# A change to a kernel

A Trainium2 kernel in raw Bass. Each change is traced through the code before it is run; then its result is given, and at the end why.

## The inputs

From the reference program:

~~~python
D_MODEL = 1024
BATCH = 1
SEQ = 512
DEPTH = 1
MEM_LEN = 256
ATTN_HEADS = 16
ATTN_KV_HEADS = 4
HEAD_DIM = 64
WINDOW = 128
BLOCK = 128
SSD_EXPAND = 2
D_INNER = SSD_EXPAND * D_MODEL
SSD_HEAD_DIM = 64
SSD_HEADS = D_INNER // SSD_HEAD_DIM
SSD_GROUPS = 8
D_STATE = 128
CONV_K = 5
CHUNK = 128
X_HEADS = 4
X_HEAD_DIM = 128
D_FF = 4 * D_MODEL
EPS = 1e-6
Q_W = ATTN_HEADS * HEAD_DIM
KV_W = ATTN_KV_HEADS * HEAD_DIM
BC_W = SSD_GROUPS * D_STATE
XBC_W = D_INNER + 2 * BC_W
DT_W = 2 * SSD_HEADS
GATE_W = 2 * D_MODEL
OFF_K = Q_W
OFF_V = OFF_K + KV_W
OFF_Z = OFF_V + KV_W
OFF_XBC = OFF_Z + D_INNER
OFF_DT = OFF_XBC + XBC_W
OFF_GATE = OFF_DT + DT_W
D_IN_PROJ = OFF_GATE + GATE_W
CHUNK_2 = 64
ROPE_THETA = 10000.0
A_HEADS = 8
A_DK = 64
A_DV = 64
CONV_K_2 = 4
B_HEADS = 8
B_KV_HEADS = 2
B_HD = 64
IDX_HEADS = 8
IDX_HD = 64
TOPK_MAX = 256
N_GROUPS = 4
EXPERTS_PER_GROUP = 4
N_EXPERTS = N_GROUPS * EXPERTS_PER_GROUP
TOPK_IN_GROUP = 2
D_EXPERT = 256
A_QK_W = A_HEADS * A_DK
def setup_inputs(seed=0):
    out = dict(first_inputs(seed))
    for name, value in second_inputs(seed + 1).items():
        if name != "x":
            out[name + "_2"] = value
    return out
def setup_inputs(seed=0):
    import zlib
    import numpy as np
    out = dict(_drawn_inputs(seed))
    spreads = {}
    factors = {'attn_sink': 7.432,
     'conv_b': 2.708,
     'd_skip': 3.666,
     'norm_cross': 5.583,
     'norm_mem': 5.48,
     'b_gate_2': 5.098,
     'a_norm_g_2': 3.445,
     'b_router_group_2': 27.217,
     'b_router_expert_2': 12.046,
     'final_norm_g_2': 8.0,
     'norm_ffn': 3.907,
     'norm2_g_2': 3.138}
    for name, (base, spread) in spreads.items():
        noise = np.random.default_rng([zlib.crc32(name.encode()), seed]).standard_normal(out[name].shape)
        drawn = base * np.exp(spread * noise) if base else spread * noise
        out[name] = jnp.asarray(drawn.astype(out[name].dtype))
    for name, factor in factors.items():
        out[name] = (out[name] * factor).astype(out[name].dtype)
    return out
~~~

## The kernel

This version passes the check below. Parts that the changes do not touch are left out, as marked.

~~~python
from contextlib import ExitStack
import numpy as np
import concourse.bass as bass
from concourse import mybir
ALU = mybir.AluOpType
ACT = mybir.ActivationFunctionType
F32 = mybir.dt.float32
I32 = mybir.dt.int32
F32R = mybir.dt.float32r
AX = mybir.AxisListType
P = 128
T = 512
NT = T // P
D = 1024
DC = D // P
# ... lines 16 to 22 left out
GH = SSD_HEADS // GROUPS
# ... lines 24 to 37 left out
EXPERTS, EG, DE = 16, 4, 256
# ... lines 39 to 46 left out
class Pair:
    def __init__(self, tensor):
        self.hi, self.lo = tensor[:, 0], tensor[:, 1]
    def shaped(self, chunks, n):
        part = Pair.__new__(Pair)
        part.hi, part.lo = (t.rearrange("p a b -> p (a b)")[:, 0:chunks * n].rearrange("p (a b) -> p a b", a=chunks)
                            for t in (self.hi, self.lo))
        return part
class Core:
    def __init__(self, nc, ctx):
        self.nc, self.ctx = nc, ctx
        self.ps = ctx.enter_context(nc.psum_tensor("ps", [P, 8, BANK], F32))
        self.ring = ctx.enter_context(nc.sbuf_tensor("ring", [P, 2, 4096], F32))
        self.ring_rounded = nc.alloc_sbuf_tensor_at("ring_rounded", [P, 2, 4096], F32R, offset=nc.sbuf_base - 4 * 8192)
        self.arena_size = 44800
        self.arena = ctx.enter_context(nc.sbuf_tensor("arena", [P, self.arena_size], F32))
# ... lines 63 to 99 left out
        for at in (hi_at, lo_at):
# ... lines 101 to 133 left out
    def __init__(self, kind, weights, act, kc, cols, slots, store, on="act", nt=T, needs=False, source=None,
                 follow=None, with_last=False, fresh=None, then=None, early=False):
        self.kind, self.weights, self.act, self.kc, self.cols = kind, weights, act, kc, cols
# ... lines 137 to 144 left out
        self.sem, self.base = sem, base
    def at(self, n):
        return self.sem, self.base + n
class Beside:
    def __init__(self, steps, costs=None, at=None, **engines):
        self.steps, self.engines, self.at = steps, engines, at
# ... lines 151 to 163 left out
class Project:
    SLOT = 2048
    RAW = 4
    def __init__(self, core, jobs, repeat=1, start=None, params=None, lead=None, beside=None, between_loads=None,
                 banks=4, rests="dve"):
        self.BANKS, self.rests = banks, rests
        self.core, self.repeat, self.pair, self.start = core, repeat, core.weights, start
# ... lines 171 to 176 left out
        chunks = follows = 0
# ... lines 178 to 197 left out
        self.count, self.chunks, self.follows = count, chunks, follows
# ... lines 199 to 223 left out
    def raw(self, k):
        par = k % self.RAW
        half = self.core.ring[:, par // 2, :]
        return half[:, (par % 2) * self.SLOT:(par % 2 + 1) * self.SLOT]
    def sync(self, sp):
        core = self.core
# ... lines 230 to 262 left out
        core, n = self.core, self.width(k)
# ... lines 264 to 266 left out
    def split_lo(self, eng, k, r):
        core, n = self.core, self.width(k)
        eng.wait_ge(core.hi_made, self.slot0 + k + 1 + r * self.n)
        eng.tensor_tensor(self.pair.lo[:, self.home(k), 0:n], self.raw(k)[:, 0:n],
                          self.pair.hi[:, self.home(k), 0:n].bitcast(F32), ALU.subtract).then_inc(core.split, 1)
# ... lines 272 to 278 left out
    def start_hi(self, act):
        if self.start:
            pair, source, kc, gain = self.start
            for c in range(kc):
                act.activation(pair.hi[:, c, :], source[:, c, :], ACT.Copy, scale=gain[:, c:c + 1]).then_inc(self.core.pair_hi, 1)
    def start_lo(self, dve):
        if self.start:
            pair, source, kc, gain = self.start
# ... lines 287 to 298 left out
    def source_lo(self, dve, k, r):
        if k < self.n and self.plan[k]["source"]:
            step = self.plan[k]
            j = step["j"]
            for c in range(j.kc):
                dve.wait_ge(self.core.pair_hi, self.chunk0 + step["chunks"] + c + 1 + r * self.chunks)
                dve.tensor_tensor(j.act.lo[:, c, 0:j.nt], j.source[:, c, 0:j.nt],
                                  j.act.hi[:, c, 0:j.nt].bitcast(F32), ALU.subtract).then_inc(self.core.pair_made, 1)
    def multiply(self, pe, k, r):
        core, nc = self.core, self.core.nc
# ... lines 309 to 315 left out
        for u in range(j.per_slot):
# ... lines 317 to 328 left out
            for c in range(j.kc):
                if step["source"] and u == 0:
                    pe.wait_ge(core.pair_made, self.chunk0 + step["chunks"] + c + 1 + r * self.chunks)
# ... lines 332 to 347 left out
        core, step = self.core, self.plan[k]
# ... lines 349 to 426 left out
class NormedPair:
    def __init__(self, core, src, gain, root, whole, pair, may_write):
        self.core, self.src, self.gain, self.root, self.whole, self.pair = core, src, gain, root, whole, pair
# ... lines 430 to 435 left out
    def scalar(self, act, c):
        if 0 <= c < DC:
            if c == 0:
                act.wait_ge(*self.may_write)
            act.wait_ge(self.core.scaled, self.scaled0 + c + 1)
            act.activation(self.pair.hi[:, c, :], self.whole[:, c, :], ACT.Copy).then_inc(self.core.pair_hi, 1)
    def vector(self, dve, c):
        if 0 <= c < DC:
            dve.scalar_tensor_tensor(out=self.whole[:, c, :], in0=self.src[:, c, :], scalar=self.gain[:, c:c + 1],
                                     in1=self.root.scale, op0=ALU.mult, op1=ALU.mult).then_inc(self.core.scaled, 1)
        if 1 <= c <= DC:
            dve.wait_ge(self.core.pair_hi, self.chunk0 + c)
            dve.tensor_tensor(self.pair.lo[:, c - 1, :], self.whole[:, c - 1, :], self.pair.hi[:, c - 1, :].bitcast(F32),
                              ALU.subtract).then_inc(self.core.pair_made, 1)
class TokenScale:
    def __init__(self, core, src, sq, scale, diag, small):
        self.core, self.src, self.sq, self.scale, self.diag, self.small = core, src, sq, scale, diag, small
# ... lines 453 to 461 left out
        core = self.core
# ... lines 463 to 475 left out
    def vector(self, dve):
        core = self.core
# ... lines 478 to 480 left out
        dve.tensor_scalar(v, core.ps[:, 4, 0:NT], 1.0 / D, EPS, ALU.mult, ALU.add).then_inc(var_ready, 1)
# ... lines 482 to 488 left out
class TokenScaleOfTwo:
    def __init__(self, core, src, sq, moving, scale, diag, one, both, small):
        self.core, self.src, self.sq, self.moving, self.scale, self.diag = core, src, sq, moving, scale, diag
        self.one, self.both, self.small = one, both, small
        self.n_squares, self.n_summed, self.n_var, self.n_root = core.norm_counts(DC, 2, 3, 2)
    def scalar(self, act):
# ... lines 495 to 498 left out
        for n, root in enumerate((self.one, r)):
            act.wait_ge(var_ready, self.n_var + n + 1)
            act.activation(root, v, ACT.Sqrt).then_inc(root_ready, 1)
    def tensor(self, pe, step):
        core = self.core
# ... lines 504 to 516 left out
    def vector(self, dve):
        core = self.core
# ... lines 519 to 522 left out
        dve.tensor_scalar(v, sums[:, :, 0], 1.0 / D, EPS, ALU.mult, ALU.add).then_inc(var_ready, 1)
# ... lines 524 to 527 left out
        dve.scalar_tensor_tensor(out=a, in0=sums[:, :, 1], scalar=1.0 / D, in1=a, op0=ALU.mult, op1=ALU.mult)
# ... lines 529 to 534 left out
        dve.tensor_tensor(self.diag, core.ident.unsqueeze(1).to_broadcast([P, NT, P]),
# ... lines 536 to 550 left out
def mixer_kernel(nc, IN, out, debug):
    with ExitStack() as ctx:
        core = Core(nc, ctx)
        ps = core.ps
        sem = core.semaphore
        core.norm_sems = [core.semaphore(n) for n in ("squares_ready", "squares_summed", "variance_ready", "root_ready")]
# ... lines 557 to 563 stand in the diff
        PROWS = 3
        rows = core.take(PROWS, P)
        cols = core.take(PROWS * P)
        col = {}
        pieces, at = [], 0
        for name, n in (("norm_mix", 8), ("norm_cross", 8), ("norm_mem", 8), ("norm_ffn", 8), ("norm_final", 8),
# ... lines 570 to 585 left out
        core.top = -(-core.top // 8) * 8
# ... lines 587 to 596 left out
        def stage_load():
            mark = core.top
            xt = core.take(NT, D)
# ... lines 600 to 643 left out
        def turn(src, dst, chunks, nt=T):
# ... lines 645 to 710 left out
        def stage_attention():
# ... lines 712 to 723 left out
            S, PR, PT = 6, 3, 3
# ... lines 725 to 732 left out
            def k_store(eng, i, u, acc, r):
                if u == 0:
                    eng.wait_ge(s_dist, 1)
                for half in range(2):
                    for copy in range(2):
                        ins = eng.tensor_tensor(keys[64 * copy:64 * copy + 64, 2 * u + half, copy, :],
# ... lines 739 to 944 left out
        def stages_ssd(attnT, gate_a):
# ... lines 946 to 979 left out
            def decay_vector(dve, step):
# ... lines 981 to 986 left out
                if step == 1:
# ... lines 988 to 991 left out
                    for d in range(2):
                        for c in range(NT):
                            ins = dve.scalar_tensor_tensor(out=a[:, d, c, :], in0=dt[:, d, c, :], scalar=-1.0,
                                                           in1=alog[:, d, :], op0=ALU.mult, op1=ALU.mult)
                    ins.then_inc(s_a_ready, 1)
# ... lines 997 to 1043 left out
            PAD = TAPS // 2
            up = core.take(4, T + 2 * PAD)
# ... lines 1046 to 1084 left out
            w_hi, w_split = (sem(f"ssd_{n}_then_expert_{later[n]}") for n in ("weights_hi_made", "weights_split"))
# ... lines 1086 to 1140 left out
            def ssd_tensor(pe):
                def features(g, n):
                    bank = BANKS_X[n]
                    pe.wait_ge(w_split, g * 5 + (n + 1))
# ... lines 1145 to 1179 left out
                def front(g, turn_last):
# ... lines 1181 to 1188 left out
                    pe.wait_ge(w_split, g * 5 + 5)
# ... lines 1190 to 1209 left out
                def back(g, between):
# ... lines 1211 to 1243 left out
            def ssd_scalar(act):
# ... lines 1245 to 1257 left out
                def copy_up(g, n):
                    act.wait_ge(u_ready, g * 4 + (n + 1))
                    after(act, conv_ready, g * 4)
                    act.activation(up[:, ORDER[n], PAD:PAD + T], ps[:, BANKS_X[n], :], ACT.Copy).then_inc(u_copied, 1)
# ... lines 1262 to 1277 left out
                def silu_z(g):
                    for t in range(NT):
                        act.wait_ge(z_ready, g * 4 + (t // 2 * 2 + 2))
                        act.activation(zt[:, t, :], ps[:, 4 + t // 2, t % 2 * GW:(t % 2 + 1) * GW],
                                       ACT.Silu).then_inc(z_stored, 1)
# ... lines 1283 to 1291 left out
                def back(g, between, early):
# ... lines 1293 to 1301 left out
                def root(g):
# ... lines 1303 to 1347 left out
            def ssd_vector(dve):
                def weights_lo(g, n):
                    src, hi, lo = weights_of(n)
                    dve.wait_ge(w_hi, g * 5 + (n + 1))
                    dve.tensor_tensor(lo, src, hi.bitcast(F32), ALU.subtract).then_inc(w_split, 1)
# ... lines 1353 to 1355 left out
                def conv(g, n):
# ... lines 1357 to 1360 left out
                    for k in range(1, TAPS):
                        dve.drain()
                        ins = dve.scalar_tensor_tensor(out=cv[:, j, :], in0=up[:, j, k:k + T],
# ... lines 1364 to 1366 left out
                def masks(g):
                    dve.wait_ge(cb_ready, g + 1)
                    for d, mask in enumerate((LE, GE)):
                        ins = dve.tensor_tensor(cb[:, d], ps[:, 3, :].rearrange("p (c n) -> p c n", c=NT),
# ... lines 1371 to 1398 left out
                def back(g, between):
# ... lines 1400 to 1426 left out
                def norm(g):
# ... lines 1428 to 1431 left out
                    for c in range(NT):
                        ins = dve.tensor_scalar(y[:, c, :], y[:, c, :], rr[:, c:c + 1], None, ALU.mult)
# ... lines 1434 to 1457 left out
            def ssd_pool(gp):
                def steps(g, n):
# ... lines 1460 to 1462 left out
                    for part, out in ((a_parts.lo, am[n % 2].lo), (a_parts.hi, am[n % 2].hi)):
                        table = part[:, 0, :].bitcast(F32).rearrange("p (d c h) -> p d c h", d=2, c=NT)
                        ins = gp.tensor_tensor(out.rearrange("p a (r l) -> p (a r) l", r=GH),
# ... lines 1466 to 1469 left out
                def weighted(g, n, t):
                    for c in range(NT):
                        ins = gp.tensor_tensor(heads(xw[:, n, c, :]), heads(xt[:, c, :]), per_head(t, g, n % 2, c), ALU.mult)
                    ins.then_inc(xw_ready, 1)
                def group(g):
# ... lines 1475 to 1484 left out
                    for c in range(NT):
                        ins = gp.tensor_tensor(heads(xd[:, c, :]), heads(xt[:, c, :]),
# ... lines 1487 to 1592 left out
        def stages_cross(memT):
# ... lines 1594 to 1603 left out
            normed = sem("cross_probs_normed")
# ... lines 1605 to 1610 left out
            root = TokenScale(core, xT, sq, *scale_buffers())
# ... lines 1612 to 1693 left out
        def stages_ffn():
            mark = core.top
            up = core.take(4, T)
            upT, hP = core.take_pair(DC, T), core.take_pair(DC, T)
            root = TokenScale(core, xT, hT, *scale_buffers())
# ... lines 1699 to 1728 left out
        def stages_second():
# ... lines 1730 to 1754 left out
            PAD = TAPS_2 - 1
            CV = 8
            up = core.take(12, T + PAD)
# ... lines 1758 to 1792 left out
            roots = TokenScaleOfTwo(core, xT, core.take(DC, T), one_and_gain, core.take(T), core.take(NT, P), final_root,
# ... lines 1794 to 1839 left out
            normed = NormedPair(core, xT, two_gains, roots, hT, hP, (s_x_parked, 32))
# ... lines 1841 to 1862 left out
            def conv_vector(dve, n):
# ... lines 1864 to 1871 left out
                if 2 <= n < 14:
                    c = n - 2
                    dve.wait_ge(s_tap, c + 1)
                    for k in range(1, TAPS_2):
                        ins = dve.scalar_tensor_tensor(out=cv[:, c % CV, :], in0=up[:, c, k:k + T],
# ... lines 1877 to 2023 left out
            LEVELS = 7
# ... lines 2025 to 2134 left out
            def probs_scalar(act, b):
                if b < NB:
# ... lines 2137 to 2141 left out
                    for i, h in enumerate(hs):
                        ins = act.activation(pr[:, b % 3, i * n:(i + 1) * n], s[:, b % 3, i * n:(i + 1) * n], ACT.Exp,
                                             bias=shift[:, t, h:h + 1], accum_out=total[:, t, h:h + 1])
                    ins.then_inc(probs_ready, 1)
# ... lines 2146 to 2153 left out
            def index_tensor(pe, step):
                kind, n, h = table[step] if step < len(table) else (None, 0, 0)
# ... lines 2156 to 2181 left out
            def index_scalar(act, step):
                kind, n, h = table[step] if step < len(table) else (None, 0, 0)
                if kind == "turn":
# ... lines 2185 to 2188 left out
                    if c in (4, 5, 10):
                        dst = ikF if c == 10 else kF[:, c - 4]
                        act.activation(dst[0:64, 0, :], src[0:64, :], ACT.Copy)
                        ins = act.activation(dst[64:128, 1, :], src[64:128, :], ACT.Copy)
                    else:
                        ins = act.activation(qF[:, c, :] if c < 4 else iqF[:, c - 6, :], src, ACT.Copy)
                    ins.then_inc(s_copied2, 1)
# ... lines 2196 to 2210 left out
            def index_vector(dve, step):
                kind, t, h = table[step - 1] if step else (None, 0, 0)
# ... lines 2213 to 2239 left out
                kind, n, h = table[step] if step < len(table) else (None, 0, 0)
# ... lines 2241 to 2372 left out
            S = core.take(4, P)
# ... lines 2374 to 2384 left out
            LAST = LEVELS - 1
# ... lines 2386 to 2395 left out
            def delta_pool(gp):
# ... lines 2397 to 2405 left out
                for c in range(NT):
                    if c + 1 < NT:
                        step_sizes(2 * c + 2)
                    for l in range(1, LEVELS):
                        for h in range(2):
# ... lines 2411 to 2414 left out
                            elif c:
                                gp.wait_ge(y_made, level_count(c - 1, LAST, h))
# ... lines 2417 to 2424 left out
            def delta_tensor(pe):
# ... lines 2426 to 2454 left out
                def level_y(c, l, h):
# ... lines 2456 to 2458 left out
                    else:
                        pe.wait_ge(x_start, 2 * c + h + 1)
                        if c:
                            pe.wait_ge(x_up, level_count(c - 1, LAST, h))
# ... lines 2463 to 2482 left out
                def uw(c):
                    pe.wait_ge(x_up, level_count(c, LAST, 1))
# ... lines 2485 to 2554 left out
            def delta_scalar(act):
# ... lines 2556 to 2562 left out
                def copy_turned(c):
                    for h in range(2):
                        act.wait_ge(n_turned, 2 * c + h + 1)
                        if c >= 2:
                            act.wait_ge(lmasked, level_count(c - 2, LAST, h))
# ... lines 2568 to 2573 left out
                for c in range(NT):
                    for l in range(1, LEVELS):
                        for h in range(2):
# ... lines 2577 to 2579 left out
                            elif c:
                                act.wait_ge(z_made, level_count(c - 1, LAST, h))
# ... lines 2582 to 2600 left out
            def delta_vector(dve):
# ... lines 2602 to 2617 left out
                def start_x(c):
                    dve.drain()
                    for h in range(2):
                        if c >= 2:
                            dve.wait_ge(y_made, level_count(c - 2, LAST, h))
# ... lines 2623 to 2626 left out
                def start_xt(c):
# ... lines 2628 to 2633 left out
                    for h in range(2):
                        dve.tensor_tensor(XT[c % 2][h], over(core.ident), XT[c % 2][h], ALU.subtract).then_inc(x_start, 1)
                def new_values(c):
                    dve.wait_ge(ws_ready, c + 1)
                    dve.tensor_tensor(V, U, scan_bank[0], ALU.subtract).then_inc(v_made, 1)
                def state(c):
# ... lines 2640 to 2647 left out
                    for q, n in of_head:
                        ins = dve.tensor_tensor(S[q, :, n], S[q, :, n], b4(scan_bank[0])[q, :, n], ALU.add)
                    ins.then_inc(state_up, 1)
# ... lines 2651 to 2690 left out
            gated, gate_b = core.take(DC, T), core.take(DC, T)
# ... lines 2692 to 2738 left out
            def back(sp):
# ... lines 2740 to 2800 left out
        def stages_moe():
            LG = EG + EXPERTS
            SPARE = TILES - EXPERTS
            x_tok = core.take(NT, D)
# ... lines 2805 to 2807 left out
            share = core.take(2, NT)
            var_in, root_in, newton_in = (core.take(NT) for _ in range(3))
            slot_i, expert_i = core.take(2, NT).bitcast(I32), core.take(8).bitcast(I32)
            rows_i = core.take(TILES + 1).bitcast(I32)
            mark = core.top
            wP = [core.take_pair(DC, 2 * DE) for _ in range(2)]
# ... lines 2814 to 2817 left out
            of_slot = core.take(2 * NT, P)
            over_edge = core.take(2 * NT, TILES + 1)
            in_tile, row_in_tile = core.take(2 * NT, TILES), core.take(2 * NT, TILES)
# ... lines 2821 to 2823 left out
            core.top = after - 2 * DC * 2 * DE
            gained_x = core.take(DC, T)
            logit = core.take(NT, LG)
            token, edge = core.take(2 * NT), core.take(TILES + 1)
# ... lines 2828 to 2836 left out
            spare_f, slot_f = core.take(SPARE), core.take(2, NT)
            assert core.top <= core.weights_at - 192
            core.top = mark + 2 * 8192
            h_tok = hT.rearrange("p c t -> p (c t)").rearrange("p (t d) -> p t d", t=NT)
            row_raw = [h_tok[:, i, :] for i in range(2)]
            small = xT.rearrange("p c t -> p (c t)")
            silu = [small[:, i * DE:(i + 1) * DE] for i in range(2)]
# ... lines 2844 to 2849 stand in the diff
            squares = core.take(NT, D)
            var, root, newton = (core.take(NT) for _ in range(3))
            core.top = mark
            (in_squares, in_var, in_root, in_scale, gained, gained_turned, weights_scaled, in_scaled) = router_signals
            s_up, s_down, s_router, s_h, s_y, s_back = (
# ... lines 2855 to 2858 left out
            (logits_made, turned, places_made, x_copied, consts, arg_ready, exps, sel_made, sums_made, slots_made, spares_made, w_hi, w_split, rows_turned, rows_hi, rows_split, up_made, silu_made, act_made, act_turned, act_copied, down_made, y_act, y_dve, joined, sq_made, var_made, root_made, normed) = expert_signals
# ... lines 2860 to 2868 left out
            def prefetch(sp):
# ... lines 2870 to 2872 left out
                sp.dma_start(wr[:, :, 0:EG], wg).then_inc(s_router[0], 16)
                sp.dma_start(wr[:, :, EG:LG], we).then_inc(s_router[0], 16)
                sp.dma_start(rb[:, 0:EG], broadcast(IN["b_router_group_2"], EG)).then_inc(s_router[0], 16)
                sp.dma_start(rb[:, EG:LG], broadcast(IN["b_router_expert_2"], EXPERTS)).then_inc(s_router[0], 16)
# ... lines 2877 to 2887 left out
            def sync(sp):
                for t in range(NT):
                    sp.wait_ge(*in_scaled.at(NT + t + 1))
                    sp.dma_start(normed_rows[t * P:(t + 1) * P, :], h_tok[:, t, :]).then_inc(rows_stored, 16)
                sp.wait_ge(*spares_made.at(1))
                spare = [sp.value_load(expert_i[0:1, k:k + 1], min_val=0, max_val=EXPERTS - 1) for k in range(SPARE)]
                which = list(range(EXPERTS)) + spare
                for t in range(-2, TILES + 1):
                    if t >= 1:
# ... lines 2897 to 2905 stand in the diff
                sp.wait_ge(*w_split.at(2 * TILES))
                sp.wait_ge(*up_made.at(TILES))
                sp.dma_start(gain, broadcast(IN["final_norm_g_2"], D)).then_inc(s_router[0], 16)
                for t in range(NT):
                    sp.wait_ge(*normed.at(t + 1))
                    sp.dma_start(out[0, t * P:(t + 1) * P, :], x_tok[:, t, :]).then_inc(s_out, 16)
                sp.wait_ge(s_out, 16 * NT)
            def tensor(pe):
                for n in range(2 * NT):
                    t, half = n // 2, n % 2
                    if n >= 6:
                        pe.wait_ge(*x_copied.at(n - 5))
                    for c in range(4):
                        mm = nc.tensor.transpose(ps[:, 2 + n % 6, c * P:(c + 1) * P],
                                                 xT[:, 4 * half + c, t * P:(t + 1) * P], core.ident)
# ... lines 2921 to 2927 left out
                for n in range(2 * NT):
                    half, t = n // NT, n % NT
                    if t == 0:
                        pe.wait_ge(*gained.at(4 * (half + 1)))
# ... lines 2932 to 2935 left out
                    for c in range(4):
                        mm = nc.tensor.transpose(ps[:, 2 + n % 6, c * P:(c + 1) * P],
                                                 gained_x[:, 4 * half + c, t * P:(t + 1) * P], core.ident)
# ... lines 2939 to 2942 left out
                nc.tensor.matmul(ps[:, 0, 64:128], core.ones, flat, start=True, stop=True).then_inc(sums_made.sem, 1)
                pe.wait_ge(*places_made.at(1))
                for n in range(2 * NT):
                    mm = nc.tensor.matmul(ps[:, 1, 0:TILES], of_slot[:, n, :], row_in_tile[:, n, :], start=n == 0,
                                          stop=n == 2 * NT - 1)
                mm.then_inc(rows_listed, 1)
                def turn_rows(i):
                    pe.wait_ge(s_h[i % 2], 16 * (i // 2 + 1))
                    if i:
                        pe.wait_ge(*rows_split.at(2 * i))
                    else:
                        pe.wait_ge(*slots_made.at(1))
                    for k in range(DC):
                        mm = nc.tensor.transpose(ps[:, k // 4, k % 4 * P:(k % 4 + 1) * P],
# ... lines 2957 to 2972 stand in the diff
                        pe.wait_ge(*act_copied.at(i))
                    for k in range(2):
                        mm = nc.tensor.transpose(ps[:, 4, k * P:(k + 1) * P],
                                                 act[i % 2].rearrange("p (m k) -> p k m", k=2)[:, k, :], core.ident)
                    mm.then_inc(act_turned.sem, 1)
                def down(i):
                    pe.wait_ge(*act_copied.at(i + 1))
                    pe.wait_ge(s_down[i % 2], 16 * (i // 2 + 1))
                    if i:
                        pe.wait_ge(*y_act.at(i))
                        pe.wait_ge(*y_dve.at(i))
                    w = down_raw[i % 2].rearrange("p (k n) -> p k n", k=2)
                    for half in range(2):
                        for k in range(2):
# ... lines 2987 to 3002 stand in the diff
                        a.wait_ge(*up_made.at(i - 1))
                    if i == 1:
                        a.wait_ge(*slots_made.at(1))
                    for j in range(2):
                        n = 2 * (i % 3) + j
                        a.wait_ge(s_up[n], 16 * (i // 3 + 1))
                        a.activation(wP[i % 2].hi[:, :, j * DE:(j + 1) * DE],
                                     up_raw[n].rearrange("p (k n) -> p k n", k=DC), ACT.Copy).then_inc(w_hi.sem, 1)
                def rows_hi_(i):
                    for half in range(2):
                        a.wait_ge(*rows_turned.at(2 * i + half + 1))
                        if i >= 2:
                            a.wait_ge(*up_made.at(i - 1))
                        a.activation(rowsP[i % 2].hi[:, 4 * half:4 * half + 4, :],
                                     ps[:, half, :].rearrange("p (k n) -> p k n", k=4), ACT.Copy).then_inc(rows_hi.sem, 1)
                for n in range(2 * NT):
                    a.wait_ge(*x_copied.at(n + 1))
                    a.activation(squares_in[:, n, :], x_tok[:, n // 2, n % 2 * 512:(n % 2 + 1) * 512], ACT.Square,
# ... lines 3021 to 3028 left out
                a.activation(e4, e4, ACT.Exp)
                a.drain().then_inc(exps.sem, 1)
                a.wait_ge(*in_scale.at(1))
                for n in range(2 * NT):
                    half, t = n // NT, n % NT
# ... lines 3034 to 3039 stand in the diff
                for t in range(TILES + 1):
                    if t:
# ... lines 3042 to 3057 stand in the diff
                    a.wait_ge(*joined.at(t + 1))
                    a.activation(squares[:, t, :], x_tok[:, t, :], ACT.Square, accum_out=var[:, t:t + 1])\
                        .then_inc(sq_made.sem, 1)
                    if t % 2:
                        a.wait_ge(*var_made.at(t // 2 + 1))
                        a.activation(root[:, t - 1:t + 1], var[:, t - 1:t + 1], ACT.Sqrt).then_inc(root_made.sem, 1)
# ... lines 3064 to 3077 left out
            def in_norm(dve):
                dve.wait_ge(s_router[0], 64)
                dve.tensor_tensor(wr, wr, col["norm2_g_2"].unsqueeze(2).to_broadcast([P, DC, LG]), ALU.mult)\
                    .then_inc(weights_scaled.sem, 1)
                for n in range(2 * NT):
                    dve.wait_ge(*turned.at(n + 1))
                    dve.tensor_copy(x_tok[:, n // 2, n % 2 * 512:(n % 2 + 1) * 512], ps[:, 2 + n % 6, :])\
# ... lines 3085 to 3088 left out
                dve.tensor_scalar(var_in, var_in, 1.0 / D, EPS, ALU.mult, ALU.add).then_inc(in_var.sem, 1)
# ... lines 3090 to 3092 left out
            def router(dve):
                dve.wait_ge(*consts.at(1))
# ... lines 3095 to 3114 left out
                dve.wait_ge(*exps.at(1))
# ... lines 3116 to 3148 left out
            def places(dve):
                dve.wait_ge(*sums_made.at(1))
# ... lines 3151 to 3173 left out
                dve.tensor_tensor(b, a, extra, ALU.subtract)
# ... lines 3175 to 3179 left out
                dve.tensor_tensor(slots16, b, base16, ALU.subtract)
# ... lines 3181 to 3193 left out
                for n, chosen in enumerate((first16, second16)):
                    dve.tensor_reduce(slot_f[:, n, :], chosen, AX.X, ALU.add)
                dve.drain()
                slots = slot_f.rearrange("p n t -> p (n t)")
                dve.tensor_tensor(over_edge, slots.unsqueeze(2).to_broadcast([P, 2 * NT, TILES + 1]),
                                  edge.unsqueeze(1).to_broadcast([P, 2 * NT, TILES + 1]), ALU.is_ge)
                dve.drain()
                dve.tensor_reduce(tile_of, over_edge, AX.X, ALU.add)
                dve.tensor_tensor(in_tile, over_edge[:, :, 0:TILES], over_edge[:, :, 1:TILES + 1], ALU.subtract)
                dve.drain()
                dve.scalar_tensor_tensor(out=place_in, in0=tile_of, scalar=-float(P), in1=slots, op0=ALU.mult, op1=ALU.add)
                dve.tensor_tensor(row_in_tile, in_tile, token.unsqueeze(2).to_broadcast([P, 2 * NT, TILES]), ALU.mult)
                dve.drain()
# ... lines 3207 to 3212 stand in the diff
                dve.drain().then_inc(slots_made.sem, 1)
            def vector(dve):
                def weights_lo(i):
                    for j in range(2):
                        n = 2 * (i % 3) + j
                        dve.wait_ge(*w_hi.at(2 * i + j + 1))
                        dve.tensor_tensor(wP[i % 2].lo[:, :, j * DE:(j + 1) * DE],
                                          up_raw[n].rearrange("p (k n) -> p k n", k=DC),
                                          wP[i % 2].hi[:, :, j * DE:(j + 1) * DE].bitcast(F32), ALU.subtract)\
                            .then_inc(w_split.sem, 1)
                def rows_lo(i):
                    for half in range(2):
                        dve.wait_ge(*rows_hi.at(2 * i + half + 1))
                        dve.tensor_tensor(rowsP[i % 2].lo[:, 4 * half:4 * half + 4, :],
                                          ps[:, half, :].rearrange("p (k n) -> p k n", k=4),
                                          rowsP[i % 2].hi[:, 4 * half:4 * half + 4, :].bitcast(F32), ALU.subtract)\
                            .then_inc(rows_split.sem, 1)
                in_norm(dve)
                router(dve)
                places(dve)
# ... lines 3233 to 3279 stand in the diff
                        allow_small_or_imprecise_dtypes=True)
                for j in range(EG):
                    gp.memset(rank[:, j:j + 1], float(EG - j))
                gp.iota(edge, pattern=[[P, TILES + 1]], base=0, channel_multiplier=0, allow_small_or_imprecise_dtypes=True)
# ... lines 3284 to 3289 stand in the diff
                    if i >= 2:
                        gp.wait_ge(*rows_turned.at(2 * (i - 1)))
# ... lines 3292 to 3299 stand in the diff
                                              in_offset=bass.IndirectOffsetOnAxis(ap=slot_i[:, n, t:t + 1], axis=0))\
                            .then_inc(s_back[t], 16)
            def all_loads(sp):
                prefetch(sp)
                sync(sp)
# ... lines 3305 to 3315 left out
        core.top = mark2
# ... lines 3317 to 3319 left out
        core.top = mark2 = core.top - DC * T
# ... lines 3321 to 3326 left out
        core.top = mark2
# ... lines 3328 to 3386 left out
~~~

## The check

Each version is built for the chip and then run in the instruction-level simulator with its race detector on. The run must end, and the outputs must be finite and agree with the reference within bounds. A version can fail by a data race, a semaphore race, a deadlock, NaN or inf, wrong values, a read of memory that it has not written, or a refusal by the build. The simulator fills memory that was never written with NaN and refuses most reads of bytes that still belong to an earlier tile.

## Change 1, to the kernel above

~~~diff
--- before.py
+++ after.py
@@ -557,7 +557,7 @@
         core.scaled, core.scaled_count = core.semaphore("norm_scaled"), 0
         TILES = EXPERTS + 2 * T // P - 1
         normed_rows = nc.dram_tensor("normed_rows", (T, D), F32, kind="Internal").ap()
-        expert_results = nc.dram_tensor("expert_results", (TILES * P, D), F32, kind="Internal").ap()
+        expert_results = nc.dram_tensor("expert_results", ((TILES - 1) * P, D), F32, kind="Internal").ap()
         core.ident = core.take(P)
         core.ones = core.take(P)
         LE, GT, LT, GE = (core.take(P) for _ in range(4))
@@ -2844,6 +2844,11 @@
             act = [small[:, (2 + i) * DE:(3 + i) * DE] for i in range(2)]
             actT = [small[:, (4 + i) * DE:(5 + i) * DE].rearrange("p (k n) -> p k n", k=2) for i in range(2)]
             y = [small[:, (6 + 4 * i) * DE:(10 + 4 * i) * DE] for i in range(2)]
+            last_parts, last_turned, second_diag = (h_tok[:, 2 + i // 2, i % 2 * 512:(i % 2 + 1) * 512]
+                                                    .rearrange("p (t n) -> p t n", t=NT) for i in range(3))
+            last_share = h_tok[:, 3, 512:512 + 2 * NT]
+            LAST = TILES - 1
+            JOIN_BANKS = ((0, 1), (2, 3), (5, 6), (4, 7))
             core.top = mark
             gain = core.take(D)
             back = core.take(2, NT, D)
@@ -2897,9 +2902,11 @@
                         if t + 1 < TILES:
                             sp.wait_ge(*down_made.at(t))
                             load_down(sp, t + 1, which[t + 1])
-                        sp.wait_ge(*y_act.at(t))
-                        sp.wait_ge(*y_dve.at(t))
-                        sp.dma_start(expert_results[(t - 1) * P:t * P, :], y[(t - 1) % 2]).then_inc(s_y[(t - 1) % 2], 16)
+                        if t - 1 < LAST:
+                            sp.wait_ge(*y_act.at(t))
+                            sp.wait_ge(*y_dve.at(t))
+                            sp.dma_start(expert_results[(t - 1) * P:t * P, :], y[(t - 1) % 2])\
+                                .then_inc(s_y[(t - 1) % 2], 16)
                     if 3 <= t + 5 < TILES:
                         sp.wait_ge(*w_split.at(2 * (t + 3)))
                         load_up(sp, t + 5, which[t + 5])
@@ -2957,16 +2964,18 @@
                                                  row_raw[i % 2].rearrange("p (m k) -> p k m", k=DC)[:, k, :], core.ident)
                         if k % 4 == 3:
                             mm.then_inc(rows_turned.sem, 1)
-                def up(i):
-                    pe.wait_ge(*rows_split.at(2 * (i + 1)))
-                    pe.wait_ge(*w_split.at(2 * (i + 1)))
-                    if i >= 2:
-                        pe.wait_ge(*act_made.at(i - 1))
+                def up(i, chunks=range(DC)):
+                    if 0 in chunks:
+                        pe.wait_ge(*rows_split.at(2 * (i + 1)))
+                        pe.wait_ge(*w_split.at(2 * (i + 1)))
+                        if i >= 2:
+                            pe.wait_ge(*act_made.at(i - 1))
                     rows_i, w_i = rowsP[i % 2], wP[i % 2]
-                    for k in range(DC):
+                    for k in chunks:
                         mm = product(nc, ps[:, 2 + i % 2, :], (rows_i.hi[:, k, :], rows_i.lo[:, k, :]),
                                      (w_i.hi[:, k, :], w_i.lo[:, k, :]), start=k == 0, stop=k == DC - 1)
-                    mm.then_inc(up_made.sem, 1)
+                    if DC - 1 in chunks:
+                        mm.then_inc(up_made.sem, 1)
                 def turn_act(i):
                     pe.wait_ge(*act_made.at(i + 1))
                     if i:
@@ -2987,16 +2996,42 @@
                             mm = nc.tensor.matmul(ps[:, 5 + half, :], actT[i % 2][:, k, :],
                                                   w[:, k, half * 512:(half + 1) * 512], start=k == 0, stop=k == 1)
                     mm.then_inc(down_made.sem, 1)
+                def turn_last_parts():
+                    pe.wait_ge(*consts.at(2))
+                    for t in range(NT):
+                        mm = nc.tensor.transpose(ps[:, 7, t * P:(t + 1) * P], last_parts[:, t, :], core.ident)
+                    mm.then_inc(sums_made.sem, 1)
+                def join_rows():
+                    pe.wait_ge(*exps.at(2))
+                    pe.wait_ge(*y_act.at(TILES))
+                    pe.wait_ge(*y_dve.at(TILES))
+                    for t in range(NT):
+                        for half in range(2):
+                            nc.tensor.matmul(ps[:, JOIN_BANKS[t][half], :], last_turned[:, t, :],
+                                             y[LAST % 2][:, half * 512:(half + 1) * 512], start=True, stop=False)
+                        pe.wait_ge(s_back[t], 32)
+                        for half in range(2):
+                            mm = nc.tensor.matmul(ps[:, JOIN_BANKS[t][half], :], second_diag[:, t, :],
+                                                  back[:, 1, t, half * 512:(half + 1) * 512], start=False, stop=True)
+                        mm.then_inc(down_made.sem, 1)
                 turn_rows(0)
-                for t in range(TILES + 1):
-                    if t < TILES:
-                        up(t)
+                for t in range(LAST):
+                    up(t)
                     if t:
                         turn_act(t - 1)
-                    if t + 1 < TILES:
-                        turn_rows(t + 1)
+                    turn_rows(t + 1)
                     if t:
                         down(t - 1)
+                    if t == LAST - 8:
+                        turn_last_parts()
+                up(LAST, range(0, 4))
+                turn_act(LAST - 1)
+                up(LAST, range(4, 6))
+                down(LAST - 1)
+                up(LAST, range(6, DC))
+                turn_act(LAST)
+                down(LAST)
+                join_rows()
             def scalar(a):
                 def weights_hi(i):
                     if i >= 2:
@@ -3034,6 +3069,9 @@
                     a.wait_ge(*gained_turned.at(n + 1))
                     a.activation(h_tok[:, t, half * 512:(half + 1) * 512], ps[:, 2 + n % 6, :], ACT.Copy,
                                  scale=root_in[:, t:t + 1]).then_inc(in_scaled.sem, 1)
+                def gate_hidden(t):
+                    a.wait_ge(*up_made.at(t + 1))
+                    a.activation(silu[t % 2], ps[:, 2 + t % 2, 0:DE], ACT.Silu).then_inc(silu_made.sem, 1)
                 weights_hi(0)
                 rows_hi_(0)
                 weights_hi(1)
@@ -3042,16 +3080,19 @@
                         a.wait_ge(*act_turned.at(t))
                         a.activation(actT[(t - 1) % 2], ps[:, 4, 0:DE].rearrange("p (k n) -> p k n", k=2), ACT.Copy)\
                             .then_inc(act_copied.sem, 1)
-                    if t < TILES:
-                        a.wait_ge(*up_made.at(t + 1))
-                        a.activation(silu[t % 2], ps[:, 2 + t % 2, 0:DE], ACT.Silu).then_inc(silu_made.sem, 1)
-                    if t + 1 < TILES:
+                    if t < LAST:
+                        gate_hidden(t)
                         rows_hi_(t + 1)
                     if t:
                         a.wait_ge(*down_made.at(t))
                         if t >= 3:
                             a.wait_ge(s_y[(t - 1) % 2], 16 * ((t - 1) // 2))
                         a.activation(y[(t - 1) % 2][:, 0:512], ps[:, 5, :], ACT.Copy).then_inc(y_act.sem, 1)
+                    if t == LAST:
+                        gate_hidden(t)
+                    if t == LAST - 7:
+                        a.wait_ge(*sums_made.at(2))
+                        a.activation(last_turned.rearrange("p t n -> p (t n)"), ps[:, 7, :], ACT.Copy).then_inc(exps.sem, 1)
                     if t + 2 < TILES:
                         weights_hi(t + 2)
                 for t in range(NT):
@@ -3207,6 +3248,8 @@
                 dve.tensor_tensor(of_slot, place_in.unsqueeze(2).to_broadcast([P, 2 * NT, P]),
                                   lane.unsqueeze(1).to_broadcast([P, 2 * NT, P]), ALU.is_equal)
                 dve.drain().then_inc(places_made.sem, 1)
+                dve.tensor_scalar(slot_f, slot_f, LAST * P - 1.0, None, ALU.min)
+                dve.drain()
                 dve.tensor_copy(slot_i, slot_f)
                 dve.wait_ge(rows_listed, 1)
                 dve.tensor_copy(rows_i[:, 0:TILES], ps[:, 1, 0:TILES])
@@ -3233,47 +3276,57 @@
                 weights_lo(0)
                 rows_lo(0)
                 weights_lo(1)
+                def gated(t):
+                    dve.wait_ge(*silu_made.at(t + 1))
+                    dve.tensor_tensor(act[t % 2], silu[t % 2], ps[:, 2 + t % 2, DE:2 * DE], ALU.mult)\
+                        .then_inc(act_made.sem, 1)
                 for t in range(TILES + 1):
-                    if t < TILES:
-                        dve.wait_ge(*silu_made.at(t + 1))
-                        dve.tensor_tensor(act[t % 2], silu[t % 2], ps[:, 2 + t % 2, DE:2 * DE], ALU.mult)\
-                            .then_inc(act_made.sem, 1)
-                    if t + 1 < TILES:
+                    if t < LAST:
+                        gated(t)
                         rows_lo(t + 1)
                     if t:
                         dve.wait_ge(*down_made.at(t))
                         if t >= 3:
                             dve.wait_ge(s_y[(t - 1) % 2], 16 * ((t - 1) // 2))
                         dve.tensor_copy(y[(t - 1) % 2][:, 512:1024], ps[:, 6, :]).then_inc(y_dve.sem, 1)
+                    if t == LAST:
+                        gated(t)
                     if t + 2 < TILES:
                         weights_lo(t + 2)
                 def join(t):
                     dve.wait_ge(s_back[t], 32)
-                    for n in range(2):
-                        dve.drain()
-                        ins = dve.scalar_tensor_tensor(out=x_tok[:, t, :], in0=back[:, n, t, :], scalar=share[:, n, t:t + 1],
-                                                       in1=x_tok[:, t, :], op0=ALU.mult, op1=ALU.add)
+                    dve.scalar_tensor_tensor(out=x_tok[:, t, :], in0=back[:, 0, t, :], scalar=share[:, 0, t:t + 1],
+                                             in1=x_tok[:, t, :], op0=ALU.mult, op1=ALU.add)
+                    dve.drain()
+                    dve.wait_ge(*down_made.at(TILES + t + 1))
+                    for half in range(2):
+                        part = x_tok[:, t, half * 512:(half + 1) * 512]
+                        ins = dve.tensor_tensor(part, ps[:, JOIN_BANKS[t][half], :], part, ALU.add)
                     ins.then_inc(joined.sem, 1)
                 def variance(t):
                     dve.wait_ge(*sq_made.at(t + 2))
                     dve.tensor_scalar(var[:, t:t + 2], var[:, t:t + 2], 1.0 / D, EPS, ALU.mult, ALU.add)\
                         .then_inc(var_made.sem, 1)
-                def last_norm(t):
+                def roots(t):
                     dve.wait_ge(*root_made.at(t // 2 + 1))
                     newton_rsqrt(core, dve, *(z[:, t:t + 2] for z in (var, root, newton)))
-                    if t == 0:
-                        dve.wait_ge(s_router[0], 64 + 16)
-                    for n in (t, t + 1):
-                        dve.scalar_tensor_tensor(out=x_tok[:, n, :], in0=x_tok[:, n, :], scalar=root[:, n:n + 1], in1=gain,
-                                                 op0=ALU.mult, op1=ALU.mult).then_inc(normed.sem, 1)
+                def scaled(t):
+                    dve.scalar_tensor_tensor(out=x_tok[:, t, :], in0=x_tok[:, t, :], scalar=root[:, t:t + 1], in1=gain,
+                                             op0=ALU.mult, op1=ALU.mult).then_inc(normed.sem, 1)
+                dve.wait_ge(*consts.at(2))
                 join(0)
                 join(1)
                 join(2)
                 variance(0)
-                last_norm(0)
+                roots(0)
+                dve.wait_ge(s_router[0], 64 + 16)
+                scaled(0)
                 join(3)
+                scaled(1)
                 variance(2)
-                last_norm(2)
+                roots(2)
+                scaled(2)
+                scaled(3)
             def pool(gp):
                 gp.iota(base16, pattern=[[P, EXPERTS]], base=0, channel_multiplier=0, allow_small_or_imprecise_dtypes=True)
                 gp.iota(order, pattern=[[1, SPARE], [0, EXPERTS]], base=0, channel_multiplier=0,
@@ -3284,6 +3337,21 @@
                 gp.iota(lane, pattern=[[1, P]], base=-P, channel_multiplier=0, allow_small_or_imprecise_dtypes=True)
                 gp.iota(token, pattern=[[0, 2], [P, NT]], base=0, channel_multiplier=1, allow_small_or_imprecise_dtypes=True)
                 gp.drain().then_inc(consts.sem, 1)
+                flat_share = share.rearrange("p n t -> p (n t)")
+                def last_tile(i):
+                    if i == 4:
+                        gp.tensor_tensor(last_share, in_tile[:, :, LAST], flat_share, ALU.mult)
+                        gp.drain()
+                        gp.tensor_tensor(of_slot, of_slot, last_share.unsqueeze(2).to_broadcast([P, 2 * NT, P]), ALU.mult)
+                    if i == 6:
+                        gp.drain()
+                        gp.tensor_tensor(flat_share, flat_share, last_share, ALU.subtract)
+                        gp.tensor_tensor(last_parts, of_slot[:, 0:NT, :], of_slot[:, NT:2 * NT, :], ALU.add)
+                    if i == 8:
+                        gp.drain()
+                        gp.tensor_tensor(second_diag, core.ident.unsqueeze(1).to_broadcast([P, NT, P]),
+                                         share[:, 1, :].unsqueeze(2).to_broadcast([P, NT, P]), ALU.mult)
+                        gp.drain().then_inc(consts.sem, 1)
                 gp.wait_ge(rows_stored, 16 * NT)
                 gp.wait_ge(*slots_made.at(1))
                 for i in range(TILES):
@@ -3292,8 +3360,10 @@
                     gp.indirect_dma_start(out=row_raw[i % 2], out_offset=None, in_=normed_rows,
                                           in_offset=bass.IndirectOffsetOnAxis(ap=rows_i[:, i:i + 1], axis=0))\
                         .then_inc(s_h[i % 2], 16)
-                gp.wait_ge(s_y[0], 16 * (TILES - TILES // 2))
-                gp.wait_ge(s_y[1], 16 * (TILES // 2))
+                    last_tile(i)
+                gp.wait_ge(*up_made.at(TILES))
+                gp.wait_ge(s_y[0], 16 * (LAST - LAST // 2))
+                gp.wait_ge(s_y[1], 16 * (LAST // 2))
                 for t in range(NT):
                     for n in range(2):
                         gp.indirect_dma_start(out=back[:, n, t, :], out_offset=None, in_=expert_results,
~~~

### Trace

1. Hunks in order.
 - `expert_results` shrinks from 23\*128 to 22\*128 rows (`TILES` = 16+8-1 = 23, `LAST` = 22).
 - New views in `h_tok`: `last_parts` row 2 cols 0:512, `last_turned` row 2 cols 512:1024, `second_diag` row 3 cols 0:512, `last_share` row 3 cols 512:520. `JOIN_BANKS` is new.
 - SP stores only tiles 0..21.
 - PE: `up` splits by chunk. `turn_last_parts` (bank 7) and `join_rows` (all banks) are new. The loop ends at 21 and a hand-written tail follows.
 - Scalar: `gate_hidden` moves after the y copy at t = 22. A bank 7 copy is added at t = 15, with a second `exps` increment.
 - DVE: slots are clamped to 2815. `gated(22)` moves. `join` adds from PSUM. The norm is regrouped.
 - Pool: `last_tile` runs at i = 4, 6, 8 with a second `consts` increment. The waits before the final gathers change.

2. DRAM bounds. Stores run while `t - 1 < LAST`, so t = 1..22, and the last writes rows 2688:2816, exactly the end. The gather uses `slot_i`, copied after the min with 22\*128-1 = 2815, so no index leaves the tensor. Row 2815 is in tile 21, which is always stored. The clamp edits `slot_f` after `tile_of`, `in_tile` and `place_in` have read it, with drains between, so placement keeps the true slot.

3. Does a clamped row add a wrong value? `last_share` = `in_tile[:, :, 22]` \* share. The subtraction leaves exactly 0 for a choice in tile 22 and the full share otherwise, so the finite row 2815 is multiplied by 0.

4. Algebra of the new product. `lane` is j-128 and `place_in` is slot - 128\*(tile+1), so `of_slot` is one-hot over rows. After the multiply and the sum of choices 0:4 and 4:8, `last_parts` is [token, t, row]. The transpose gives [row, t, token], and `lhsT.T @ rhs` with y[22%2] = y[0] gives token by column. `second_diag` is diag(share 1) against `back[:, 1, t]`, and DVE adds share 0 times `back[:, 0, t]`. All three terms appear once.

5. Pool chain. At i = 4 `last_share` is written, drained, then read. At i = 6 a drain comes before `of_slot` is read, and at i = 8 another before `share[:, 1, :]`. The final drain carries `consts` to 2. `h_tok` rows 2 and 3 were last read by the `normed_rows` stores; Pool waits `rows_stored` 64 first. PE's old read of `of_slot` precedes `rows_listed`, which DVE waits for before `slots_made`. All operands are in SBUF. DVE's `join` reads `share` only after `consts.at(2)`.

6. Do `of_slot` and `in_tile` survive until i = 6? They are taken after `wP`. Later scratch starts at `after - 2 * DC * 2 * DE`, and `weights_hi(1)` waits for `slots_made` because such scratch is reused. The definitions of `after`, `rowsP`, `up_raw` and `down_raw` are left out, so neither an overlap with these arrays nor one with `h_tok` rows 2 and 3 can be shown. The printed takes put both arrays above the two 8192-float weight pairs. This remains the residual risk.

7. `turn_last_parts`: PE calls it after t = 14 and waits `consts` 2. Pool at i = 8 needs `rows_turned` 14, met by `turn_rows(6)` in PE trip 5. Scalar waits `sums_made` 2 at t = 15, after `up_made` 16, which PE issues after the transposes, so no cycle arises. Bank 7 previously held gained transposes, read before `in_scaled`, far upstream. `exps` 1 and 2 both come from Scalar in order, `sums_made` both from PE, `consts` both from Pool, so each threshold has one meeting increment.

8. Tail on PE. `up(22, 0..3)` waits `rows_split` 46, `w_split` 46 and `act_made` 21. `turn_act(21)` needs `act_made` 22 and `act_copied` 21. Chunks 4, 5 follow, then `down(21)` needs `act_copied` 22, `y_act` 21, `y_dve` 21. Chunks 6, 7 raise `up_made` to 23. Scalar at t = 22 takes `act_turned` 22, `down_made` 22, y, then `up_made` 23: the same order. DVE takes `down_made` 22, y, then `silu_made` 23. PE's `turn_act(22)` then gets `act_made` 23, and `down(22)` gets `act_copied` 23. No cycle.

9. Is the open group harmed? It sits in bank 2 (22 % 2), while the transposes write bank 4 and down writes 5 and 6. The Trainium skill's PSUM page says a first matmul clears bits only in its own 2 KiB bank on the written quadrants, so the partial sum stays.

10. Store counts. y[0] gets tiles 0,2..20 = 11 stores and y[1] 1,3..21 = 11. Pool waits 16\*11 on each. At t = 23 the y[0] writers wait 16\*11, which is met. Tile 22 is never stored and `y[0]` is not overwritten afterwards.

11. `back` lies over `wP` (1024 + 8192 floats from `mark`). The last-tile store no longer orders that, but `gp.wait_ge(*up_made.at(TILES))` does: `up(22)` waited all splits, and matmuls complete in program order by the Trainium skill's TensorE page.

12. `JOIN_BANKS` against old readers: 0 and 1 by `rows_split` 46; 2 and 3 by `act_made` 23; 5 and 6 by `y_act` and `y_dve` 23; 4 by `act_copied` 23; 7 by `exps` 2. Every wait stands earlier on PE. Each t has its own two banks, so DVE reading t = 0 never meets PE writing t = 1.

13. `join(t)` waits `down_made` 23+t+1, that is 24..27, matching one increment per t. Each group starts on `last_turned` and stops on `second_diag` after `s_back[t]` 32, the full count of two gathers. The drain separates the two writes of `x_tok`, and each add has one PSUM input, which is legal.

14. Norm. `scaled(0)` follows the gain wait 80. `scaled(1)` after `join(3)` uses a root already made. `roots(2)` touches columns 2:4 only. Scalar's squares of `x_tok` rows 0 and 1 precede their scaling through `sq_made` 2, and `normed` still rises for rows 0..3 in order. Scalar's root for 2, 3 follows `variance(2)`, with no wait turned backwards.

15. Weighing. No printed line shows a fault. The riskiest new accesses are the joined matmuls into all eight banks, closed by `rows_split` 46, `act_made` 23, `y_act` and `y_dve` 23, `act_copied` 23 and `exps` 2, and the late reads of `of_slot`, whose layout is only partly printed. The forecast is a pass.

Verdict before the run: it passes the check (chance of passing: 80 in 100).

### Result

The version passed the check. It also gave the right result on a Trainium2 chip.

## Why change 1 passed

A near version failed with a data race:

~~~text
RaceCondition: Single-core race (core 0)
READ(arena) without proper synchronization with prior op WRITE(arena) which is Pool instruction #590, but this READ is only synchronized with Pool instructions through #589.
Prior Instruction I-19688 :  PL TensorTensor out=[dt.float32@arena_set+42848:[[44800, 128], [1, 1024]]] in=[dt.float32@arena_set+42848:[[44800, 128], [1, 1024]], dt.float32@arena_set+9248:[[44800, 128], [1, 8], [0, 128]]] op=AluOpType.mult 
Current Instruction I-19698 :  PL TensorTensor out=[dt.float32@arena_set+7712:[[44800, 128], [1, 512]]] in=[dt.float32@arena_set+42848:[[44800, 128], [1, 512]], dt.float32@arena_set+43360:[[44800, 128], [1, 512]]] op=AluOpType.add 
~~~

From that version to this one:

~~~diff
--- before.py
+++ after.py
@@ -558,5 +558,5 @@
         TILES = EXPERTS + 2 * T // P - 1
         normed_rows = nc.dram_tensor("normed_rows", (T, D), F32, kind="Internal").ap()
-        expert_results = nc.dram_tensor("expert_results", (TILES * P, D), F32, kind="Internal").ap()
+        expert_results = nc.dram_tensor("expert_results", ((TILES - 1) * P, D), F32, kind="Internal").ap()
         core.ident = core.take(P)
         core.ones = core.take(P)
@@ -3345,4 +3345,5 @@
                         gp.tensor_tensor(of_slot, of_slot, last_share.unsqueeze(2).to_broadcast([P, 2 * NT, P]), ALU.mult)
                     if i == 6:
+                        gp.drain()
                         gp.tensor_tensor(flat_share, flat_share, last_share, ALU.subtract)
                         gp.tensor_tensor(last_parts, of_slot[:, 0:NT, :], of_slot[:, NT:2 * NT, :], ALU.add)
~~~

The easiest place to break is the Pool work spread over `last_tile`. At `i == 4` Pool multiplies `of_slot` in place. At `i == 6` the `last_parts` add reads both halves of `of_slot`, and only the `gp.drain()` opening that branch orders the two.

The near version lacks that drain. Its message names a WRITE at `arena_set+42848`, 1024 elements, scaled by eight values at 9248. The READ takes 512 elements each at 42848 and 43360 and writes 7712. These are the `of_slot` multiply and the `last_parts` add. The offsets agree: 7712 is `h_tok` row 2, and 9248 is 1536 floats later, row 3 column 512, which is `last_share`. The READ was synchronized only through #589 and the write is #590, so the drain at `i == 4`, which stands before the multiply, did not cover it.

The deciding rule comes from the message: a later Pool read needs synchronization with the earlier Pool write, and queue order did not count. The gathers issued in between do not supply it. The smaller `expert_results` is a separate edit: the last stored row is 2815 and the min caps indices at 2815.

The near version on a chip: not run. Both operands cover the same 128 partitions, and the GPSIMD page describes stale reads for partitions that a different core wrote, so harm there is not shown.

The trace in hindsight. The forecast was right. Step 5 decided it: "At i = 6 a drain comes before `of_slot` is read", exactly the line the near version lacks. It gave no rule for why the drain is needed, and step 15 ranked the joined matmuls and the late `of_slot` reads as riskiest.

Recounted: stores 11 and 11, `down_made` 24 to 27, `rows_split` 46, `rows_turned` 14 at `i == 8`, last stored rows 2688:2816.

Step 6 rested on left-out lines (`after`, `rowsP`, `up_raw`, `down_raw`), and its reason for the `slots_made` wait in `weights_hi` was a guess. The simulator pass settles its overlap doubt for the simulated run, and the right chip result agrees.

To carry over. When Pool work is split into stages between other Pool instructions, check for each stage that a drain, or a wait that covers the write, stands after the last Pool write of every buffer it reads; a drain placed before that write, or gathers issued in between, did not satisfy the race detector.
